# A change to a kernel

A Trainium2 kernel in Tile. Each change is traced through the code before it is run; then its result is given, and at the end why.

## The inputs

From the reference program:

~~~python
D_MODEL = 1024
BATCH = 1
SEQ = 1024
DEPTH = 2
CHUNK = 64
Q_BLOCK = 128
A_HEADS = 8
A_HEAD_DIM = 64
A_WIDTH = A_HEADS * A_HEAD_DIM
IDX_HEADS = 8
IDX_DIM = 64
TOPK_MAX = 256
B_WIDTH = 512
B_GROUPS = 8
SHORT_CONV = 3
C_WIDTH = 512
POOL_WINDOWS = (2, 4, 8, 16)
C_GROUPS = len(POOL_WINDOWS)
C_GROUP_DIM = C_WIDTH // C_GROUPS
D_HEADS = 8
D_NOPE = 64
D_ROPE = 32
D_V = 64
Q_LORA = 384
KV_LORA = 256
ROPE_BASE = 10000.0
D_FF = 2816
FFN_CONV = 3
LN_EPS = 1e-5
RMS_EPS = 1e-6
DN_ALPHA = (2 * DEPTH) ** 0.25
DN_BETA = (8 * DEPTH) ** -0.25
NEG = -1e30
EVEN_SIZES = (A_WIDTH, A_WIDTH, A_WIDTH, IDX_HEADS * IDX_DIM, IDX_DIM, IDX_HEADS,
              B_WIDTH, B_WIDTH, B_WIDTH)
EVEN_IN = sum(EVEN_SIZES)
EVEN_OUT = A_WIDTH + B_WIDTH
ODD_SIZES = (C_WIDTH, Q_LORA, KV_LORA, D_ROPE)
ODD_IN = sum(ODD_SIZES)
ODD_OUT = C_WIDTH + D_HEADS * D_V
N_EVEN = (DEPTH + 1) // 2
N_ODD = DEPTH // 2
kernel_name = "hybrid_streaming_dsa_shortconv_pool_mla"
~~~

The reference program's inputs, by name, type and shape:

~~~text
x: float32 [1, 1024, 1024]
c: float32 [1, 1024]
ada_w: float32 [2, 1024, 6144]
ada_b: float32 [2, 6144]
ln_mix_g: float32 [2, 1024]
ln_mix_b: float32 [2, 1024]
ln_ffn_g: float32 [2, 1024]
ln_ffn_b: float32 [2, 1024]
ev_w_in: float32 [1, 1024, 3656]
ev_conv_w: float32 [1, 3, 512]
ev_w_out: float32 [1, 1024, 1024]
od_w_in: float32 [1, 1024, 1184]
pool_w: float32 [1, 4, 128, 128]
pool_scale: float32 [1, 512]
q_norm_g: float32 [1, 384]
w_uq: float32 [1, 384, 768]
kv_norm_g: float32 [1, 256]
w_ukv: float32 [1, 256, 1024]
od_w_out: float32 [1, 1024, 1024]
ffn_w_up: float32 [2, 1024, 5632]
ffn_conv_w: float32 [2, 3, 5632]
ffn_w_down: float32 [2, 2816, 1024]
~~~

## The kernel

This version passes the check below. Parts that the changes do not touch are left out, as marked.

~~~python
import numpy as np
from contextlib import ExitStack
from copy import copy
from itertools import chain
import concourse.bass as bass
import concourse.tile as tile
from concourse import mybir
from concourse._compat import with_exitstack
F32 = mybir.dt.float32
F32R = mybir.dt.float32r
I32 = mybir.dt.int32
BF16 = mybir.dt.bfloat16
# ... lines 13 to 16 left out
P = 128
D = 1024
S = 1024
KD = D // P
HALF = 512
DEPTH = 2
D_FF = 2816
NPAIR = D_FF // P
GRP = NPAIR // 2
ALPHA = (2 * DEPTH) ** 0.25
LN_EPS = 1e-5
RMS_EPS = 1e-6
TOPK = 256
BIG = 1e30
LOWEST = -3e38
NEGMASK = -float(2 ** 100)
NH = 8
# ... lines 34 to 42 stand in the diff
    w = np.asarray(w)
    k = w.shape[0] // P
    return np.ascontiguousarray(
        w[:, cols].reshape(k, P, -1).transpose(1, 0, 2).reshape(P, -1)
    )
def _chan(v):
    v = np.asarray(v)
    return np.ascontiguousarray(v.reshape(-1, P).T)
def layout(inp):
    a = {}
    inp = {k: np.asarray(v) for k, v in inp.items()}
    a["xT"] = np.ascontiguousarray(inp["x"][0].T).reshape(KD, P, S)
    a["cT"] = _chan(inp["c"][0])
    a["ada_w"] = np.ascontiguousarray(
        inp["ada_w"].reshape(DEPTH, D, 6, KD, P).transpose(0, 2, 3, 4, 1)
    )
    a["c_row"] = np.ascontiguousarray(np.broadcast_to(inp["c"], (P, D)))
    a["ada_0"] = np.ascontiguousarray(
        inp["ada_w"][0, :, : 2 * D].reshape(KD, P, 2, KD, P).transpose(3, 1, 0, 2, 4)
    ).reshape(KD, P, KD, 2 * P)
    a["ada_b"] = _chan(inp["ada_b"])
    a["ln"] = np.concatenate(
        [_chan(inp[n]) for n in ("ln_mix_g", "ln_mix_b", "ln_ffn_g", "ln_ffn_b")], axis=1
    )
    r = np.arange
    w = inp["ev_w_in"][0]
# ... lines 69 to 75 left out
    a["w_ev"] = np.stack([_tiles(w, r(s, s + 128)) for s in starts])
    a["ev_conv"] = np.ascontiguousarray(
        inp["ev_conv_w"][0].reshape(3, 4, P).transpose(2, 1, 0)
    )
    a["w_evo"] = np.stack(
        [_tiles(inp["ev_w_out"][0], r(128 * i, 128 * i + 128)) for i in range(KD)]
    )
    w = inp["od_w_in"][0]
    a["w_od"] = np.stack([_tiles(w, r(128 * i, 128 * i + 128)) for i in range(9)])
    sw = np.concatenate([r(16, 32), r(0, 16)])
    a["w_kr"] = _tiles(w, np.concatenate([1152 + r(32), 1152 + sw]))
    a["pool_w"] = np.ascontiguousarray(inp["pool_w"][0])
    a["pool_s"] = _chan(inp["pool_scale"][0])
    a["lat_g"] = np.concatenate(
        [_chan(inp["q_norm_g"][0]), _chan(inp["kv_norm_g"][0])], axis=1
    )
    a["w_uq"] = np.stack(
        [
            _tiles(inp["w_uq"][0], np.concatenate([96 * h + r(96), 96 * h + 64 + sw]))
# ... lines 95 to 97 left out
    a["w_uk"] = np.stack(
        [
            _tiles(
                inp["w_ukv"][0],
                np.concatenate([256 * p + r(64), 256 * p + 128 + r(64)]),
# ... lines 103 to 106 left out
    a["w_uv"] = _tiles(
        inp["w_ukv"][0], np.concatenate([128 * h + 64 + r(64) for h in range(NH)])
    )
    a["w_odo"] = np.stack(
        [_tiles(inp["od_w_out"][0], r(128 * i, 128 * i + 128)) for i in range(KD)]
    )
    a["w_up"] = np.stack(
        [
            np.stack(
                [_tiles(inp["ffn_w_up"][l], r(128 * i, 128 * i + 128)) for i in range(2 * NPAIR)]
            )
            for l in range(DEPTH)
        ]
    )
    a["ffn_conv"] = np.stack(
        [
            np.ascontiguousarray(
                inp["ffn_conv_w"][l].reshape(3, 2 * NPAIR, P).transpose(2, 1, 0)
            )
            for l in range(DEPTH)
        ]
    )
    def pairs(w, k, d):
        k = np.concatenate([r(P * i, P * i + P) for i in k])
        return [
# ... lines 132 to 160 stand in the diff
    dist = -np.abs(p_ + 896 - j_).astype(f)
    dist = np.where((p_ < 64) & (j_ >= 960), f(-BIG), dist)
    a["c_dist"] = dist.astype(f)
    a["c_id"] = np.eye(P, dtype=f)
    blk = np.arange(2, 8)[None, :]
    limit = blk * 128 + 64 + 64 * (p_ >= 64)
    a["c_lim"] = np.concatenate([limit - (TOPK - 1), TOPK - (limit - (TOPK - 1))], axis=1).astype(f)
    a["c_bits"] = np.ascontiguousarray(
        np.broadcast_to(
            np.repeat((1 << np.arange(31)).astype(np.int32), 6)[None, :], (P, 31 * 6)
        )
    )
    slopes = np.array([2.0 ** (-(i + 1)) for i in range(NH)])
    a["c_qs"] = np.ascontiguousarray(
        np.repeat((64 ** -0.5 / slopes).reshape(4, 2), 64, axis=1).T.astype(f)
# ... lines 176 to 178 left out
    cs = np.concatenate([np.cos(ang), np.cos(ang), -np.sin(ang), np.sin(ang)], axis=0)
    a["c_rope"] = np.ascontiguousarray(
        np.concatenate([cs, 96 ** -0.5 * cs], axis=0).astype(f)
# ... lines 182 to 192 left out
def trunk(ctx, tc, t, out):
    nc = tc.nc
    V, A, G, T = nc.vector, nc.scalar, nc.gpsimd, nc.tensor
    def pool(name, bufs=1, side="left", space=None):
        if space is not None:
# ... lines 198 to 208 left out
    def defer(delay, fn):
        later.append((clock[0] + delay, len(later), fn))
        later.sort(key=lambda e: e[0])
    def tick():
        while later and later[0][0] <= clock[0]:
            later.pop(0)[2]()
    def drain():
        while later:
            later.pop(0)[2]()
    def load(dst, src, eng=None):
        (eng or nc.sync).dma_start(dst, src)
    def const(name, shape, dt=F32, src=None):
        c = cpool.tile(shape, dt, name=name)
        load(c, t[src or name])
# ... lines 223 to 230 left out
    def half(hf):
        return slice(hf * HALF, (hf + 1) * HALF)
    def split(hi, lo, src, lo_eng="dve"):
        A.copy(hi, src)
        (V if lo_eng == "dve" else G).tensor_tensor(lo, src, hi.bitcast(F32), ALU.subtract)
    def fetch(src, name):
        raw = wpool.tile([P, 1024], F32, tag="raw", name=f"raw_{name}", bufs=2)
        load(raw[:, : src.shape[-1]], src)
        return raw
    def divide(raw, n, name, lo_eng="dve"):
        hi = wpool.tile([P, 1024], F32R, tag="whi", name=f"whi_{name}")
        lo = wpool.tile([P, 1024], F32R, tag="wlo", name=f"wlo_{name}")
        split(hi[:, :n], lo[:, :n], raw[:, :n], lo_eng=lo_eng)
        return hi[:, :n], lo[:, :n]
    def weights(src, name, lo_eng="dve"):
        raw = fetch(src, name)
        with tc.high_priority(offset=AHEAD):
            return divide(raw, src.shape[-1], name, lo_eng)
    def mm3(ps, w, x, start, stop, more=False):
        (wh, wl), (xh, xl) = w, x
        T.matmul(ps, lhsT=wh, rhs=xh, start=start, stop=False, skip_group_check=more)
        T.matmul(ps, lhsT=wh, rhs=xl, start=False, stop=False, skip_group_check=more)
        T.matmul(ps, lhsT=wl, rhs=xh, start=False, stop=stop, skip_group_check=more)
        spend(3 * max(ps.shape[-1], 60) / 2400.0)
    def project(ps, w, m, xs):
        n = len(xs)
        for k in range(n):
            o = slice(k * m, (k + 1) * m)
            mm3(ps, (w[0][:, o], w[1][:, o]), xs[k], k == 0, k == n - 1)
        tick()
    ident = const("ident", [P, P], src="c_id")
    ones = wpool.tile([P, 1024], F32, tag="raw", name="ones", bufs=2)[:, :2]
# ... lines 263 to 265 left out
    cT = wpool.tile([P, 1024], F32, tag="raw", name="cT", bufs=2)[:, :KD]
    load(cT, t["cT"])
    ln = const("ln", [P, 8 * DEPTH * 4])
    cond = cpool.tile([P, KD], F32, name="cond")
    A.activation(cond, cT, AF.Silu)
# ... lines 271 to 274 left out
    mod = [cpool.tile([P, 6, KD], F32, name=f"mod{l}") for l in range(DEPTH)]
    def columns(hi, lo, n):
        ps = bank("cs")
        for j in range(n):
            for x in (hi, lo):
                T.matmul(
# ... lines 281 to 283 left out
                    start=x is hi,
                    stop=x is lo,
# ... lines 286 to 288 left out
    def bias_of(l, p):
        b = p.tile([P, 6, KD], F32, name=f"ada_b{l}", bufs=1)
        load(b, t["ada_b"][:, l * 48 : l * 48 + 48].rearrange("p (a b) -> p a b", b=KD))
# ... lines 292 to 297 left out
    class Modulation:
        def __init__(self, tp, bp, l, parts, n, bufs):
# ... lines 300 to 302 left out
            self.cond = tp.tile([P, D], F32, tag="cond", name=f"cond_row{l}", bufs=1)
            load(self.cond, t["c_row"])
            A.activation(self.cond, self.cond, AF.Silu)
            self.done = 0
        def step(self):
# ... lines 308 to 313 left out
            for e in range(D // n):
                o = slice(e * n, (e + 1) * n)
                raw = self.tp.tile([P, n], F32, tag="mod_raw", name="mod_raw", bufs=self.bufs)
# ... lines 317 to 332 left out
        f = cpool.tile([P, 4, KD], F32, tag="affine", name=name, bufs=2)
# ... lines 334 to 340 left out
    class Stream:
# ... lines 342 to 357 left out
        def row(self, tag, name, dt=F32):
            if tag == "mod_raw":
                return [self.rows.tile([P, HALF], dt, tag=tag, name=name, bufs=2) for _ in "01"]
            w = S + 2 if tag[0] == "u" else S
            x = self.rows.tile([P, w], dt, tag=tag, name=name, bufs=1 if tag == "cond" else 2)
            return [x[:, half(e)] for e in range(2)]
# ... lines 364 to 368 left out
        def xs(self, hf):
# ... lines 370 to 375 left out
    SQUARES = [(f"sq{e}", "ln_sq", 1) for e in range(2)] + [
        (tag, "ln_sq") for tag in ("sq", "sq", "xo", "xo", "h32", "h32")
    ]
    class Norm:
        def __init__(self, st, hf, gate, first=False, r=None):
# ... lines 381 to 390 left out
        def tile(self, tag, name, bufs=None):
            n = self.c.stop - self.c.start
            return self.st.tmp.tile([P, HALF], F32, tag=tag, name=name, bufs=bufs)[:, :n]
        def residual(self, dt, ps):
            xa = self.st.tmp.tile([P, HALF], F32, tag="xa", name="xa")
            if self.first:
                load(xa, t["xT"][dt, :, half(self.hf)])
                G.tensor_scalar(xa, xa, ALPHA, 0.0, ALU.mult, ALU.add)
            else:
                load(xa, xa_dram[self.hf, dt])
            self.r[dt] = self.st.r.tile([P, HALF], F32, tag="r", name="r")
            self.gated(dt, ps, xa)
        def more(self, dt, ps):
            self.gated(dt, ps, self.r[dt])
# ... lines 405 to 409 left out
        def add(self, n, order=range(KD)):
# ... lines 411 to 417 left out
        def mean(self):
# ... lines 419 to 422 left out
            if self.end:
                self.sq = []
                for dt in range(KD):
                    V.tensor_tensor(r[dt], r[dt], mean, ALU.subtract)
                    self.sq.append(self.tile(*SQUARES[dt]))
# ... lines 428 to 473 left out
    class Early:
# ... lines 475 to 479 left out
        def fetch(self):
            if not self.steps:
                return
            hf, dt = self.steps.pop(0)
            raw = self.pool.tile([P, 1024], F32, tag="raw", name=f"raw_{self.wsrc}_e", bufs=2)
            load(raw[:, :HALF], t[self.wsrc][dt][:, self.k0 * P : (self.k0 + 4) * P])
            load(raw[:, HALF:], t["xT"][dt, :, half(hf)] if self.first else xa_dram[hf, dt])
            self.loaded.append((hf, dt, raw))
        def prepare(self):
            if not self.loaded:
                return
            hf, dt, raw = self.loaded.pop(0)
            hi = wpool.tile([P, 1024], F32R, tag="whi", name=f"whi_{self.wsrc}_e")
            lo = wpool.tile([P, 1024], F32R, tag="wlo", name=f"wlo_{self.wsrc}_e")
            split(hi[:, :HALF], lo[:, :HALF], raw[:, :HALF])
            if self.first:
                G.tensor_scalar(raw[:, HALF:], raw[:, HALF:], ALPHA, 0.0, ALU.mult, ALU.add)
            self.ready.append((hf, dt, raw, hi, lo))
        def product(self):
            if self.ready:
                hf, dt, raw, hi, lo = self.ready[0]
                self.ps = bank("early")
                project(self.ps, (hi, lo), P, self.xs)
        def store(self):
            if self.ready:
                hf, dt, raw, hi, lo = self.ready.pop(0)
                xa, ps = raw[:, HALF:], self.ps
                V.scalar_tensor_tensor(xa, ps, self.gate[:, dt : dt + 1], xa, ALU.mult, ALU.add)
                load(xa_dram[hf, dt], xa)
        def stages(self):
            self.fetch()
            yield
            yield
            while self.loaded or self.ready:
                if self.loaded[0][1] == 0:
                    self.xs = []
                    yield from self.ysplit(self.loaded[0][0], self.xs)
                self.prepare()
                self.fetch()
                yield
                yield
                self.product()
# ... lines 522 to 524 left out
    def out_proj(st, wsrc, k0, ysplit, gate, f, first):
        for hf in range(2):
            ks = range(8) if hf else range(k0, k0 + 4)
            xs = ysplit(hf, ks)
            nm = Norm(st, hf, gate, first and hf)
            for dt in range(KD):
                src = t[wsrc][dt][:, ks[0] * P : (ks[-1] + 1) * P]
                w = weights(src, f"{wsrc}_{hf}_{dt}", lo_eng="pool" if hf else "dve")
                ps = bank("oproj")
                project(ps, w, P, xs)
                nm.residual(dt, ps)
# ... lines 536 to 538 left out
    class Ffn:
        def __init__(self, l, st, gate, f, dst, between):
# ... lines 541 to 543 left out
            with ExitStack() as s:
                self.bp = s.enter_context(pool(f"blk{l}", bufs=12))
                self.taps = self.bp.tile([P, 2 * NPAIR, 3], F32, name=f"taps{l}", bufs=1)
                load(self.taps, t["ffn_conv"][l])
                self.t2, self.t3, self.t4 = ([self.block(e) for _ in range(4)] for e in "234")
                self.cv = s.enter_context(pool(f"cv{l}", bufs=2))
# ... lines 550 to 552 left out
                with ExitStack() as f:
                    self.fx = f.enter_context(pool(f"fx{l}", bufs=2, space=PSUM))
                    with ExitStack() as u:
                        self.tmp = u.enter_context(pool(f"up{l}"))
                        self.strassen()
                    with ExitStack() as u:
                        self.tmp = u.enter_context(pool(f"dn{l}"))
# ... lines 560 to 564 left out
        def activate(self, pr, hf, us):
            y = []
            for n, (c, u) in enumerate(zip((pr, NPAIR + pr), us)):
                y.append(self.cv.tile([P, HALF], F32, tag=f"cv{n}", name="cv"))
# ... lines 569 to 576 left out
            return lambda eng=None: load(self.z[pr, :, half(hf)], y[0], eng)
        def plain(self):
            l, st = self.l, self.st
            with ExitStack() as s:
# ... lines 581 to 584 left out
                for hf in range(2):
                    xs = st.xs(hf)
                    if hf:
                        self.sums()
                    for pr in range(PLAIN):
                        last = hf and pr == PLAIN - 1
                        w, ps = [], []
                        for n in range(2):
                            c = pr + n * NPAIR
                            w.append(weights(t["w_up"][l, c], f"up{l}_{hf}_{c}", "pool" if hf else "dve"))
                            ps.append(bank("up"))
                            if not last:
                                self.part(ps[n], w[n], xs, PAIRED if hf else range(KD))
                        if last:
                            for ks in (range(4), range(4, 8)):
                                for n in range(2):
                                    self.part(ps[n], w[n], xs, ks)
                                if ks[0] == 0:
                                    self.first_sum()
                        us = []
                        for n in range(2):
# ... lines 606 to 610 left out
                            us.append(u)
# ... lines 612 to 614 left out
                        else:
                            self.stores.append(store)
        def part(self, ps, w, xs, ks):
            for n, k in enumerate(ks):
                o = slice(k * P, (k + 1) * P)
                mm3(
                    ps, (w[0][:, o], w[1][:, o]), xs[k],
                    n == 0 and k == 0, n == len(ks) - 1 and k == KD - 1,
                )
            tick()
        def sums(self):
            st = self.st
            self.t1 = []
            for k in range(4):
                b11, b21 = (st.tmp.tile([P, HALF], F32, tag="h32", name="blk") for _ in range(2))
                b12, b22 = st.kept[k], st.kept[k + 4]
                b = st.t[0].bitcast(F32)
                G.tensor_tensor(b11, b[:, 0, k], b[:, 1, k], ALU.add)
                G.tensor_tensor(b21, b[:, 0, k + 4], b[:, 1, k + 4], ALU.add)
                t1 = st.tmp.tile([P, HALF], F32, tag=("xa", "acc")[k // 2], name="t1")
                V.tensor_tensor(t1, b12, b11, ALU.subtract)
                V.tensor_tensor(b12, b22, b12, ALU.subtract)
                V.tensor_tensor(b22, b22, t1, ALU.subtract)
                G.tensor_tensor(b21, b21, b22, ALU.subtract)
                for dst, src in ((self.t2, b22), (self.t3, b12), (self.t4, b21)):
                    x = dst[k]
                    split(x[:, 0], x[:, 1], src, "pool" if dst is self.t4 else "dve")
                self.t1.append(t1)
        def first_sum(self):
            b = self.st.t[1]
            for k in range(4):
                split(b[:, 0, k], b[:, 1, k], self.t1[k])
        def room(self):
            for tag in ("cond", "mod_raw", "rawg", "rawg", "u0", "u0", "u1", "u1"):
                self.st.row(tag, "room")
            self.tmp.tile([P, HALF], F32R, tag="wh", name="room", bufs=4)
            self.tmp.tile([P, HALF], F32, tag="s", name="room", bufs=2)
        def fetch(self, n):
            if n >= NPAIR:
                self.fetch_down(n - NPAIR)
                return
            with tc.high_priority(offset=AHEAD):
                v = fetch(t["w_up"][self.l, n], f"upv{self.l}_{n}")
                if n == PLAIN:
                    g = fetch(t["w_up"][self.l, NPAIR + n], f"upg{self.l}_{n}")
                else:
                    g = self.st.rows.tile([P, 1024], F32, tag="rawg", name="rawg", bufs=2)
# ... lines 662 to 685 stand in the diff
                    hi = wpool.tile([P, 1024], F32R, tag="whi", name=f"whi_{name}s{self.l}_{n}")
                    lo = wpool.tile([P, 1024], F32R, tag="wlo", name=f"wlo_{name}s{self.l}_{n}")
                    split(hi[:, c1], lo[:, c1], s1)
                    G.tensor_tensor(s2, s1, v[:, c0], ALU.subtract)
                    split(hi[:, c0], lo[:, c0], s2)
                    G.tensor_tensor(g[:, c0], v[:, c0], g[:, c0], ALU.subtract)
                    G.tensor_tensor(v[:, c1], v[:, c1], s2, ALU.subtract)
                    self.w = {
                        "a11": (a[0][:, c0], a[1][:, c0]), "a12": (a[0][:, c1], a[1][:, c1]),
                        "s2": (hi[:, c0], lo[:, c0]), "s1": (hi[:, c1], lo[:, c1]),
                    }
                if step != 0:
                    self.w["s3"] = small(g[:, c0], "s3")
                    self.w["a22"] = small(g[:, c1], "a22")
                    self.w["s4"] = small(v[:, c1], "s4")
        def product(self, ps, w, b, start):
            n = len(b)
            for k in range(n):
                o = slice(k * P, (k + 1) * P)
                mm3(
                    ps, (w[0][:, o], w[1][:, o]), b[k], start and k == 0, k == n - 1,
                    more=not start,
                )
            tick()
        def strassen(self):
            l, st, tmp = self.l, self.st, self.tmp
            t2, t3, t4 = ([(x[:, 0], x[:, 1]) for x in y] for y in (self.t2, self.t3, self.t4))
            b11, b21 = st.xs(0)[:4], st.xs(0)[4:]
            t1, b22 = st.xs(1)[:4], st.xs(1)[4:]
            first, second = slice(2, HALF + 2), slice(HALF + 2, S + 2)
            product = self.product
            def out(dst, ps, add=False):
                with tc.high_priority(offset=AHEAD):
                    if add:
                        V.tensor_tensor(dst, ps, dst, ALU.add)
                    else:
                        A.copy(dst, ps)
            def inputs():
                return [
# ... lines 725 to 730 stand in the diff
            self.fetch(PLAIN + 1)
            for store in self.stores:
                store()
            self.stores = []
            prev = None
            def finish_gate(prev):
                x, z, w, u, pr = prev
                product(x, w["a22"], t4, False)
                out(u[1][:, first], x)
            def finish_value(prev):
                x, z, w, u, pr = prev
                product(z, w["s4"], b22, False)
                out(u[0][:, second], z, True)
                for hf in range(2):
                    self.activate(pr, hf, [e[:, hf * HALF : (hf + 1) * HALF + 2] for e in u])()
            for n in range(PLAIN, NPAIR):
                w = self.w
                u = u if n == PLAIN else inputs()
                end = n == NPAIR - 1
                x = self.fx.tile([P, HALF], F32, tag="x", name="up")
                product(x, w["a11"], b11, True)
                out(u[0][:, first], x)
                y = bank("up")
                product(y, w["a12"], b21, True)
                for e in u:
# ... lines 756 to 784 stand in the diff
                prev = x, z, w, u, n
# ... lines 786 to 836 stand in the diff
                for e, x in enumerate(self.st.row(tag, "r")):
                    load(x, xa_dram[hf, d + 4 * e])
# ... lines 839 to 857 stand in the diff
                product(x, w["a22"], b["t4"], False)
                self.add(0, d + 4, x)
            def finish_value(prev):
# ... lines 861 to 959 stand in the diff
                nm = Norm(self.st, hf, self.gate, r=self.res[hf])
                parts = [nm]
                if hf and last:
# ... lines 963 to 973 stand in the diff
    def ffn(l, st, gate, f, dst, between=None):
        Ffn(l, st, gate, f, dst, between)
    class Unit:
        def __init__(self, tmp, psum, i, scores_fn, peak_fn, weigh_fn, v_fn, out_fn):
            self.tmp, self.psum, self.i, self.w = tmp, psum, i, (i + 1) * P
            self.scores_fn, self.peak_fn, self.weigh_fn = scores_fn, peak_fn, weigh_fn
            self.v_fn, self.out_fn = v_fn, out_fn
        def scores(self):
            n = S if self.i >= 4 else HALF
            self.ps = self.psum.tile([P, n], F32, tag=f"s{n}", name="s", bufs=1)
            self.scores_fn(self.ps)
        def peak(self):
# ... lines 986 to 998 left out
        def normalise(self):
            pr = self.pr[:, : self.w]
            G.tensor_scalar(pr, pr, self.rs, 0.0, ALU.mult, ALU.add)
        def transpose(self):
            self.pt = []
            for c in range(0, self.i + 1, 4):
# ... lines 1005 to 1011 left out
                self.pt.append(pt[:, : m * P])
        def evacuate(self):
            for c, pt in enumerate(self.pt):
                n = pt.shape[-1]
                ph = self.tmp.tile([P, HALF], F32R, tag="ph", name="ph", bufs=3)
                pl = self.tmp.tile([P, HALF], F32R, tag="pl", name="pl", bufs=3)
                split(ph[:, :n], pl[:, :n], pt)
                self.pt[c] = (ph, pl)
        def values(self):
            self.yps = self.psum.tile([P, P], F32, tag="y", name="yps", bufs=1)
            vh, vl = self.v_fn()
            for j in range(self.i + 1):
                ph, pl = self.pt[j // 4]
                o = slice((j % 4) * P, (j % 4) * P + P)
                mm3(
# ... lines 1027 to 1031 left out
    def pipeline(units, tasks):
# ... lines 1033 to 1035 left out
        with tc.manual_schedule(engines={E.Activation, E.DVE, E.Pool}):
            k = 0
            while k < n + 6 or active:
# ... lines 1039 to 1048 left out
                active = [g for g in active if next(g, g) is None]
# ... lines 1050 to 1052 left out
                tick()
                k += 1
    def scores(ps, i, qhl, khl, rows):
        qc = slice(i * P, (i + 1) * P)
        w = (i + 1) * P
        for c in range(0, w, HALF):
            e = min(c + HALF, w)
            mm3(
# ... lines 1061 to 1066 left out
    def stack(dst, src, c, scale=None):
        for n in range(2):
            own, rest = slice(64 * n, 64 * n + 64), slice(64 - 64 * n, 128 - 64 * n)
            A.copy(dst[n][own, c], src[own])
            V.tensor_tensor(dst[n][rest, c], src[own], dst[n][own, c].bitcast(F32), ALU.subtract)
    def scores2(ps, i, q, kh, kl, rows):
        qc = slice(i * P, (i + 1) * P)
# ... lines 1074 to 1094 left out
    tmp = ipx.enter_context(pool("idxtmp", bufs=2, side="right"))
# ... lines 1096 to 1103 left out
    def start_load(k):
        raw = tmp0.tile([P, KD, 2 * P], F32, tag="ada0", name="ada0")
        load(raw, t["ada_0"][k])
        x = tmp.tile([P, S], F32, tag="rl", name="x")
        load(x, t["xT"][k], A)
        acc = tmp0.tile([P, 2 * P], F32, tag="acc0", name="acc0", bufs=2)
        V.tensor_scalar(acc, raw[:, 0], cond[:, 0:1], None, ALU.mult)
        for j in range(1, KD):
            V.scalar_tensor_tensor(acc, raw[:, j], cond[:, j : j + 1], acc, ALU.mult, ALU.add)
        hi = tmp0.tile([P, 2 * P], F32R, tag="hi0", name="hi0", bufs=2)
        lo = tmp0.tile([P, 2 * P], F32R, tag="lo0", name="lo0", bufs=2)
        split(hi, lo, acc)
        return x, hi, lo
    def start_mod(k, x, hi, lo):
        ps = columns(hi, lo, 2)
        for part in range(2):
            set_mod(0, part, slice(k, k + 1), ps[:, part : part + 1], bias0)
        A.activation(x, x, AF.Identity, bias=mod[0][:, 0, k : k + 1], scale=mod[0][:, 1, k : k + 1])
        for hf in range(2):
            split(h.t[hf][:, 0, k], h.t[hf][:, 1, k], x[:, half(hf)], "pool")
    w_first = [None] * 3
    first = [
# ... lines 1126 to 1130 left out
        for n, m, ps in first:
# ... lines 1132 to 1159 left out
    for hf in range(2):
        c = half(hf)
        ps = first[0][2][:, c]
# ... lines 1163 to 1173 left out
        for hf in range(2):
# ... lines 1175 to 1181 left out
    for _ in more_queries(2):
        pass
    ps = bank("wit")
# ... lines 1185 to 1190 left out
        return tmp.tile([P, S], F32, tag=tag, name=tag)
    class Projections:
# ... lines 1193 to 1200 left out
        def steps(self):
# ... lines 1202 to 1204 left out
            at = {"q": 20, "k": 24, "v": 4, "cg": 12, "xb": 16, "bg": 8}
            src = [t["w_ev"][at[nm] + m] for nm, m in kinds]
# ... lines 1207 to 1298 left out
    tmp = prj.enter_context(pool("prj", bufs=1, side="right"))
# ... lines 1300 to 1308 left out
    class Rows:
# ... lines 1310 to 1320 left out
        def exclude(self, j):
            _, d, w = self.blk[j]
# ... lines 1323 to 1326 left out
        def setup(self):
# ... lines 1328 to 1339 left out
            _, _, w = self.blk[2]
# ... lines 1341 to 1345 left out
        def signs(self):
            _, d, w = self.blk[2]
# ... lines 1348 to 1366 left out
        def step_up(self):
            _, d, w = self.blk[2]
# ... lines 1369 to 1399 left out
    for _ in range(LEAD):
# ... lines 1401 to 1432 left out
        for _ in products:
# ... lines 1434 to 1439 left out
    with ExitStack() as s:
        pp = s.enter_context(pool("pair", bufs=2, side="right"))
        tmp = s.enter_context(pool("att", bufs=3, side="right"))
        psum = s.enter_context(pool("att_ps", space=PSUM))
        pairs = {}
        def prepare(m):
            shapes = (("q", [P, S]), ("k", [P, S]), ("v", [P, 8, P]))
            for nm, shape in shapes:
                pairs[m, nm] = tuple(
                    pp.tile(shape, F32R, tag=nm + e, name=nm + e) for e in "hl"
                )
            for hf in range(2):
                c, r = half(hf), slice(4 * hf, 4 * hf + 4)
                for nm, o in (("q", c), ("k", c), ("v", r)):
                    src = {"q": q32[:, m, c], "k": k32[:, m, c]}.get(nm)
                    if src is None:
                        src = v32[:, r, m * P : (m + 1) * P]
                    hi, lo = pairs[m, nm]
                    split(hi[:, o], lo[:, o], src)
                    if m:
                        yield
# ... lines 1461 to 1490 left out
        early = Early("w_evo", 4, mod[0][:, 2], True, ysplit, wpool)
        for _ in prepare(0):
# ... lines 1493 to 1501 left out
    with ExitStack() as s:
        yp = s.enter_context(pool("ysp"))
        def ysplit(hf, ks):
            xs = []
# ... lines 1506 to 1516 left out
        for _ in range(3):
# ... lines 1518 to 1541 left out
    def rotate(dst, ps, a0, rtab0, c, tmp, tag1, tag2):
        t1 = tmp.tile([P, HALF], F32, tag=tag1, name="rot1", bufs=2)
        t2 = tmp.tile([P, HALF], F32, tag=tag2, name="rot2", bufs=1) if tag2 else h.spare("rot2")
# ... lines 1545 to 1549 left out
    with ExitStack() as s:
        tmp = s.enter_context(pool("odprj", bufs=1))
# ... lines 1552 to 1575 left out
        for hf in range(2):
            c = half(hf)
            xs = h.xs(hf)
# ... lines 1579 to 1639 left out
    with ExitStack() as s:
        vp = s.enter_context(pool("mlav", side="right"))
        pp = s.enter_context(pool("mlap", bufs=2, side="right"))
        tmp = s.enter_context(pool("mlat", bufs=2, side="right"))
# ... lines 1644 to 1740 left out
        def ysplit(hf, xs):
            for k in range(4):
                src = ycp.tile([P, HALF], F32, tag="ycl", name="ycl")
# ... lines 1744 to 1748 left out
        early = Early("w_odo", 0, mod[1][:, 2], False, ysplit, ycp)
# ... lines 1750 to 1755 left out
    with ExitStack() as s:
        yp = s.enter_context(pool("ysp2"))
        def ysplit2(hf, ks):
            xs = []
            for k in ks:
                src = yp.tile([P, HALF], F32, tag="ydl", name="ydl", bufs=6)
# ... lines 1762 to 1767 left out
    last = cpool.tile([P, 4, KD], F32, tag="affine", name="last", bufs=2)
# ... lines 1769 to 1791 left out
~~~

## The check

Each version is built for the chip and then run in the instruction-level simulator with its race detector on. The run must end, and the outputs must be finite and agree with the reference within bounds. A version can fail by a data race, a semaphore race, a deadlock, NaN or inf, wrong values, a read of memory that it has not written, or a refusal by the build. The simulator fills memory that was never written with NaN and refuses most reads of bytes that still belong to an earlier tile. Tile gives a tile its slot at its first write; tiles of one tag take their slots in the order in which the code first writes them, while other ready work may be reordered; a deadlock over slots is found when the kernel is built.

## Change 1, to the kernel above

~~~diff
--- before.py
+++ after.py
@@ -34,9 +34,16 @@
 AHEAD = 600
 PAIRED = (0, 4, 1, 5, 2, 6, 3, 7)
 PLAIN = 4
-GROUPS = ((0, 1, 2), (3, 4, 5), (6, 7, 8))
-REST = (9, 10)
+UNITS = [
+    (n % 4, range(*k))
+    for n, k in enumerate(
+        [(0, 1), (0, 2), (0, 3), (0, 3), (1, 4), (2, 5), (3, 6), (3, 6), (4, 7), (5, 8), (6, 8), (6, 8), (7, 8)]
+    )
+]
+REST = (8, 9, 10)
 SETS = ("b11", "b21", "b22", "t2", "t1", "t3", "t4")
+USED = ("b11", "b21", "t2", "t1", "t3", "t4", "b22")
+POOLED = ("t3", "t4")
 FILL = (1.4, 1.6)
 LEAD = 2
 def _tiles(w, cols):
@@ -132,29 +139,16 @@
             _tiles(w[o : o + GRP * P][k], r(P * e, P * e + P))
             for e in (d, d + 4) for o in (0, GRP * P)
         ]
-    a["w_dn"] = np.stack(
-        [
-            np.stack(
-                [
-                    np.stack(
-                        [
-                            np.concatenate(pairs(inp["ffn_w_down"][l], k, d), axis=1)
-                            for d in range(4)
-                        ]
-                    )
-                    for k in GROUPS
-                ]
-            )
-            for l in range(DEPTH)
-        ]
-    )
-    a["w_dr"] = np.stack(
-        [
-            np.stack(
-                [np.concatenate(pairs(inp["ffn_w_down"][l], REST, d), axis=1) for d in range(4)]
-            )
-            for l in range(DEPTH)
-        ]
+    a["w_dn"], a["w_dr"] = (
+        np.stack(
+            [
+                np.concatenate(
+                    [x for d, k in blocks for x in pairs(inp["ffn_w_down"][l], k, d)], axis=1
+                )
+                for l in range(DEPTH)
+            ]
+        )
+        for blocks in (UNITS, [(d, REST) for d in range(4)])
     )
     f = np.float32
     p_, j_ = np.arange(P)[:, None], np.arange(S)[None, :]
@@ -662,24 +656,29 @@
                     load(g, t["w_up"][self.l, NPAIR + n])
             self.raw = v, g
         def fetch_down(self, n):
-            if n < 4 * len(GROUPS):
-                w = t["w_dn"][self.l, n // 4, n % 4]
-                m = w.shape[-1] // 2
+            if n < len(UNITS):
+                m = 2 * P * len(UNITS[n][1])
+                o = sum(4 * P * len(k) for _, k in UNITS[:n])
                 with tc.high_priority(offset=AHEAD):
                     self.raw = [
-                        fetch(w[:, e * m : (e + 1) * m], f"dn{e}{self.l}_{n}") for e in range(2)
+                        fetch(t["w_dn"][self.l][:, o + e * m : o + (e + 1) * m], f"dn{e}{self.l}_{n}")
+                        for e in range(2)
                     ]
-        def prepare(self, n, name, m=HALF, step=None):
+        def prepare(self, n, name, step=None):
             (v, g), tmp = self.raw, self.tmp
+            size = HALF if name == "up" or step == 0 else 3 * P
+            m = HALF if name == "up" else P * len(UNITS[n][1])
             def small(src, name):
-                hi, lo = (tmp.tile([P, m], F32R, tag=f"w{e}", name=f"w{e}", bufs=4) for e in "hl")
+                hi, lo = (
+                    tmp.tile([P, size], F32R, tag=f"w{e}", name=f"w{e}", bufs=4)[:, :m] for e in "hl"
+                )
                 split(hi, lo, src)
                 return hi, lo
             c0, c1 = slice(0, m), slice(m, 2 * m)
-            with tc.high_priority(offset=AHEAD if m == HALF else 600):
+            with tc.high_priority(offset=AHEAD):
                 if step != 1:
-                    few = 1 if step is None and m < HALF else 2
-                    s = [tmp.tile([P, m], F32, tag="s", name="s", bufs=few) for _ in range(few)]
+                    few = 2 if size == HALF else 1
+                    s = [tmp.tile([P, size], F32, tag="s", name="s", bufs=few)[:, :m] for _ in range(few)]
                     s1, s2 = s[0], s[-1]
                     G.tensor_tensor(s1, g[:, c0], g[:, c1], ALU.add)
                     a = divide(v, 2 * m, f"{name}a{self.l}_{n}")
@@ -725,6 +724,8 @@
                     st.rows.tile([P, S + 2], F32, tag=f"u{n}", name="u", bufs=2) for n in range(2)
                 ]
             self.room()
+            self.slots()
+            self.res = [[None] * KD for _ in range(2)]
             u = inputs()
             self.fetch(PLAIN)
             self.prepare(PLAIN, "up")
@@ -756,29 +757,28 @@
                     V.memset(e[:, 0:2], 0.0)
                 out(u[0][:, first], y, True)
                 if end:
-                    self.operands(0, slice(0, 7))
+                    self.operands(0)
                 if prev:
                     finish_gate(prev)
                 product(x, w["s2"], t2, False)
                 out(u[0][:, second], x)
                 if end:
-                    self.prepare(0, "dn", P * len(GROUPS[0]), 0)
+                    self.prepare(0, "dn", 0)
                 else:
                     self.prepare(n + 1, "up")
                     self.fetch(n + 2)
                 if n == NPAIR - 2:
-                    self.open_group(0)
-                    self.inputs(0, st.row("cond", "z") + st.row("mod_raw", "z"))
-                    self.inputs(1, st.row("rawg", "z") + st.row("rawg", "z"))
+                    self.inputs(0, st.row("rawg", "z") + st.row("rawg", "z"))
+                    self.residual(0, "cond", "mod_raw")
                 if prev:
                     finish_value(prev)
                 if end:
-                    self.inputs(2, st.row("u0", "z") + st.row("u1", "z"))
+                    self.inputs(1, st.row("u0", "z") + st.row("u1", "z"))
                 z = bank("up")
                 product(z, w["s1"], t1, True)
                 if end:
-                    self.operands(1, slice(0, 7))
-                    self.operands(2, slice(0, 2))
+                    self.residual(1, "rawg", "rawg")
+                    self.operands(1)
                 product(x, w["s3"], t3, False)
                 out(u[1][:, second], x)
                 out(u[1][:, second], z, True)
@@ -786,51 +786,34 @@
                 if self.between is not None:
                     self.between(st.rows, self.tmp, n - PLAIN)
             finish_gate(prev)
-            self.operands(2, slice(2, 7))
-            self.res = [[None] * KD for _ in range(2)]
-            self.residual(0, "cond", "mod_raw")
-            self.residual(1, "rawg", "rawg")
             finish_value(prev)
             drain()
         def slots(self):
-            st = self.st
-            a, b = ([x[:, :, k] for k in range(KD)] for x in st.t)
-            t2, t3, t4 = ([x for x in y] for y in (self.t2, self.t3, self.t4))
-            early = [(x, True) for x in a]
-            return early + [(x, False) for x in t2 + b[:4] + t3 + t4 + b[4:]]
-        def open_group(self, g):
+            a, b = ([x[:, :, k] for k in range(KD)] for x in self.st.t)
+            x = a + self.t2 + b[:4] + self.t3 + self.t4 + b[4:]
             n = len(SETS)
-            if g == 0:
-                self.free, self.gone = self.slots(), []
-                self.sets = None
-                take = [self.free.pop(0) for _ in range(3 * n)]
-                jobs = [take[n * k : n * k + n] for k in range(3)]
-            else:
-                self.gone = [x for e in self.use for x in self.sets[e]]
-                first = self.free
-                jobs = [first, self.gone[0 : 2 * n : 2], self.gone[1 : 2 * n : 2]]
-                self.free = self.gone[2 * n :]
-            self.k = GROUPS[g]
-            self.next = {e: [jobs[k][i] for k in range(3)] for i, e in enumerate(SETS)}
-            self.raws = [None] * 3
-        use = ("b11", "b21", "t2", "t1", "t3", "t4", "b22")
+            self.room_k = [x[n * k : n * k + n] for k in range(4)]
+            self.at, self.raws = {}, {}
+            self.first_room = a[-1]
         def inputs(self, k, raw):
             self.raws[k] = raw
+            self.at[k] = dict(zip(SETS, self.room_k[k % 4]))
+            self.room_k[k % 4] = [self.at[k][e] for e in USED]
             with tc.high_priority(offset=AHEAD):
                 for n in range(4):
-                    load(raw[n], self.z[self.k[k] + n // 2 * GRP, :, half(n % 2)])
+                    load(raw[n], self.z[k + n // 2 * GRP, :, half(n % 2)])
                 G.tensor_tensor(raw[1], raw[3], raw[1], ALU.subtract)
-        def operands(self, k, which):
+        def operands(self, k, which=slice(0, 7)):
             b11, t3, b21, b22 = self.raws[k]
             src = {"b11": b11, "b21": b21, "b22": b22, "t2": b11, "t1": b22, "t3": t3, "t4": b21}
-            with tc.high_priority(offset=0):
+            with tc.high_priority(offset=AHEAD):
                 for e in SETS[which]:
-                    x = self.next[e][k][0]
-                    split(x[:, 0], x[:, 1], src[e])
+                    x = self.at[k][e]
+                    split(x[:, 0], x[:, 1], src[e], "pool" if e in POOLED else "dve")
                     if e == "b11":
-                        V.tensor_tensor(b11, t3, b11, ALU.add)
+                        G.tensor_tensor(b11, t3, b11, ALU.add)
                     elif e == "b22":
-                        V.tensor_tensor(b22, b22, b11, ALU.subtract)
+                        G.tensor_tensor(b22, b22, b11, ALU.subtract)
                         G.tensor_tensor(b21, b21, b11, ALU.subtract)
         def residual(self, d, *tags):
             for hf, tag in enumerate(tags):
@@ -839,19 +822,16 @@
                     self.res[hf][d + 4 * e] = x
         def add(self, hf, dt, ps):
             r = self.res[hf][dt]
-            with tc.high_priority(offset=600):
+            with tc.high_priority(offset=2 * AHEAD):
                 V.scalar_tensor_tensor(r, ps, self.gate[:, dt : dt + 1], r, ALU.mult, ALU.add)
         def down(self):
             l, st, tmp, product = self.l, self.st, self.tmp, self.product
-            zx = [self.cv.tile([P, HALF], F32, tag=f"cv{n % 2}", name="zx") for n in range(4)]
-            zx += [tmp.tile([P, HALF], F32, tag="zx", name="zx", bufs=4) for _ in range(4)]
-            def ring(n):
-                zx.extend(zx[:n])
-                del zx[:n]
-                return zx[-n:]
-            m = P * len(GROUPS[0])
-            self.prepare(0, "dn", m, 1)
+            raws = [[self.cv.tile([P, HALF], F32, tag=f"cv{n % 2}", name="zx") for n in range(4)]]
+            raws.append([tmp.tile([P, HALF], F32, tag="zx", name="zx", bufs=4) for n in range(4)])
+            self.prepare(0, "dn", 1)
             self.fetch_down(1)
+            self.inputs(2, raws[1])
+            self.operands(2)
             prev = None
             def finish_gate(prev):
                 x, z, w, b, d = prev
@@ -861,99 +841,79 @@
                 x, z, w, b, d = prev
                 product(z, w["s4"], b["b22"], False)
                 self.add(1, d, z)
-            for n in range(4 * len(GROUPS)):
-                g, d = divmod(n, 4)
-                if d == 0:
-                    self.sets = self.next
+            for n, (d, ks) in enumerate(UNITS):
                 w = self.w
-                b = {e: [(x[:, 0], x[:, 1]) for x, _ in self.sets[e]] for e in SETS}
+                b = {e: [(x[:, 0], x[:, 1]) for x in (self.at[k][e] for k in ks)] for e in SETS}
                 x = self.fx.tile([P, HALF], F32, tag="x", name="dn")
+                new = {1: 3, 4: 4, 5: 5, 6: 6, 8: 7}.get(n)
+                if new:
+                    self.operands(new, slice(0, 5))
                 product(x, w["a11"], b["b11"], True)
                 self.add(0, d, x)
                 y = bank("dn")
                 product(y, w["a12"], b["b21"], True)
                 self.add(0, d, y)
-                if d == 3:
-                    self.ahead(g + 1, 0)
                 if prev:
                     finish_gate(prev)
                 product(x, w["s2"], b["t2"], False)
                 self.add(1, d, x)
-                if n + 1 < 4 * len(GROUPS):
-                    self.prepare(n + 1, "dn", m)
+                if n + 1 < len(UNITS):
+                    self.prepare(n + 1, "dn")
                     self.fetch_down(n + 2)
+                if prev:
+                    finish_value(prev)
+                if new:
+                    self.operands(new, slice(5, 7))
+                coming = {0: 3, 3: 4, 4: 5, 5: 6, 7: 7}.get(n)
+                if coming:
+                    self.inputs(coming, raws[(coming + 1) % 2])
                 if n == 0:
                     self.residual(2, "u0", "u1")
                     self.residual(3, "u0", "u1")
-                if d == 2:
-                    self.more(g + 1, ring)
-                if d == 3:
-                    self.ahead(g + 1, 1)
-                if prev:
-                    finish_value(prev)
-                if d == 0:
-                    self.begin(g + 1, ring)
                 z = bank("dn")
                 product(z, w["s1"], b["t1"], True)
                 self.add(1, d + 4, z)
-                if d == 3:
-                    self.ahead(g + 1, 2)
                 product(x, w["s3"], b["t3"], False)
                 self.add(1, d + 4, x)
-                if d == 3:
-                    self.ahead(g + 1, 3)
+                self.left_over(n, raws)
                 prev = x, z, w, b, d
             finish_gate(prev)
-            self.left_over(1, ring)
             finish_value(prev)
-        def begin(self, g, ring):
-            if g < len(GROUPS):
-                self.open_group(g)
-                self.inputs(0, ring(4))
-                self.operands(0, slice(0, 7))
-                return
-            self.gone = [x for e in self.use for x in self.sets[e]]
-            room = [x for x, early in self.free + self.gone if not early]
-            self.room_x, self.room_w = (room[:4], room[12:16]), room[4:12]
-            self.x = [None, None]
-            self.left_over(0, ring)
-        def more(self, g, ring):
-            if g < len(GROUPS):
-                for k in (1, 2):
-                    self.inputs(k, ring(4))
-                return
-            self.left_weights(0)
-        def ahead(self, g, step):
-            if g < len(GROUPS):
-                if step == 0:
-                    for e in range(3):
-                        for k in (1, 2):
-                            self.operands(k, slice(e, e + 1))
-                elif step < 3:
-                    for k in (1, 2):
-                        self.operands(k, slice(2 + step, 3 + step))
-                else:
-                    for e in (5, 6):
-                        for k in (1, 2):
-                            self.operands(k, slice(e, e + 1))
-                return
-            if step < 3:
-                self.left_weights(step + 1)
-        def left_over(self, hf, ring):
-            raw = ring(4)
-            self.x[hf] = []
+            self.left_inputs(1, self.room_k[3], raws)
+        def left_over(self, n, raws):
+            if n == 9:
+                self.left_x, self.left_w = [None, None], {}
+                self.left_inputs(0, self.room_k[0], raws)
+            elif n == 10:
+                self.left_weights(0, self.room_k[1])
+            elif n == 12:
+                self.left_weights(2, self.room_k[2])
+        def left_inputs(self, hf, room, raws):
+            raw = raws[0] + raws[1]
+            self.left_x[hf] = []
             with tc.high_priority(offset=AHEAD):
                 for n, k in enumerate(REST + tuple(e + GRP for e in REST)):
                     load(raw[n], self.z[k, :, half(hf)])
-                    x = self.room_x[hf][n]
+                    x = room[n]
                     split(x[:, 0], x[:, 1], raw[n])
-                    self.x[hf].append((x[:, 0], x[:, 1]))
-        def left_weights(self, p):
-            with tc.high_priority(offset=AHEAD):
-                raw = fetch(t["w_dr"][self.l, p], f"dr{self.l}_{p}")
-                for e in range(2):
-                    x = self.room_w[2 * p + e]
-                    split(x[:, 0], x[:, 1], raw[:, half(e)])
+                    self.left_x[hf].append((x[:, 0], x[:, 1]))
+        def left_weights(self, d, room):
+            room = [x for x in room if x is not self.first_room]
+            m = 2 * P * len(REST)
+            for n in range(4):
+                e = d + n // 2 + n % 2 * 4
+                o = (2 * (d + n // 2) + n % 2) * m
+                xs = room[3 * (n // 2) : 3 * (n // 2) + 3]
+                with tc.high_priority(offset=AHEAD):
+                    raw = fetch(t["w_dr"][self.l][:, o : o + m], f"dr{self.l}_{e}")
+                    x, y = xs[n % 2 * 2], xs[1]
+                    split(x[:, 0], x[:, 1], raw[:, :HALF])
+                    c = slice(n % 2 * 2 * P, n % 2 * 2 * P + 2 * P)
+                    split(y[:, 0, c], y[:, 1, c], raw[:, HALF:m])
+                self.left_w[e] = [
+                    (z[:, 0, i * P : i * P + P], z[:, 1, i * P : i * P + P])
+                    for z, i in [(x, i) for i in range(4)] + [(y, n % 2 * 2 + i) for i in range(2)]
+                ]
         def rest(self):
             last = self.dst is not None
             for hf in range(2):
@@ -963,11 +923,12 @@
                     parts = [nm.part(slice(o, o + 256)) for o in (0, 256)]
                     parts[1].end = True
                 for p in parts:
+                    x = [(h[:, p.c], l[:, p.c]) for h, l in self.left_x[hf]]
                     for n, dt in enumerate(PAIRED):
-                        w = self.room_w[n]
                         ps = bank("dn")[:, : p.c.stop - p.c.start]
-                        x = [(h[:, p.c], l[:, p.c]) for h, l in self.x[hf]]
-                        self.product(ps, (w[:, 0], w[:, 1]), x, True)
+                        for k, w in enumerate(self.left_w[dt]):
+                            mm3(ps, w, x[k], k == 0, k == len(x) - 1)
+                        tick()
                         p.more(dt, ps)
                         p.add(n, PAIRED)
                     p.finish(self.f(), None if last else self.st, self.dst)
~~~

### Trace

1. The diff, in its order.
- Constants: `GROUPS` becomes `UNITS`, 13 pairs (d, range). `REST` goes from two values to three. `USED` and `POOLED` are new.
- `layout`: `w_dn` and `w_dr` become flat [DEPTH, 128, width].
- `fetch_down`, `prepare`: column offsets, tags `raw`, `wh`, `wl`, `s`.
- `strassen`: `slots()` and `self.res` come early. Inputs 0 move to `rawg` and inputs 1 to `u0`/`u1`; residual 0 goes to `cond`/`mod_raw` and residual 1 to `rawg`, both inside the loop.
- `slots`, `inputs`, `operands`: four rooms of seven split slots, reused by `k % 4`. Some work moves to Pool.
- `add`: only the priority changes.
- `down`: a rolling schedule over `UNITS`, with `raws` as two fixed lists of four tiles.
- `left_over`, `left_inputs`, `left_weights`, `rest`: three left-over pairs, six k blocks, weights packed three slots per two outputs.

2. Do the units cover each product once? With d = n % 4:
- d0 has units 0, 4, 8, 12: {0}, {1,2,3}, {4,5,6}, {7}.
- d1 has {0,1}, {2,3,4}, {5,6,7}.
- d2 and d3 have {0,1,2}, {3,4,5}, {6,7}.

Each covers 0..7. `D_FF // P` is 22, so `GRP` is 11, and `REST` adds 8, 9, 10. All 11 pairs are covered.

3. Layout against fetch. `pairs` gives four blocks of 128·len(k) columns, ordered e=d then e=d+4, each with o=0 then o=GRP·P. A unit is 4·P·len wide, as in `o = sum(4 * P * len(k) ...)`. Half e starts at o+e·m, m = 2·P·len. Unit 0 has m=256; unit 2 has m=768, within raw's 1024. The last unit starts at 31·512=15872 and ends at 16384, which is 32·512. In `prepare`, m=P·len puts `c0`, `c1` on the two o blocks. This closes.

4. Does `prepare` change tile sizes within a tag? In the up pool, `size` is HALF for "up" and for step 0, with `few` 2, as `room` has it. In the dn pool `size` is 384, `few` is 1, and `wh`/`wl` keep bufs=4. With one `s` tile, s1 and s2 are the same bytes: `split(hi[:, c1], lo[:, c1], s1)` comes before `G.tensor_tensor(s2, s1, v[:, c0], ...)`, so the overwrite follows the read. The old call had m=384 with the same counts, so neither pool grows.

5. The rooms. `x = a + t2 + b[:4] + t3 + t4 + b[4:]` has 8+4·5=28 entries, four sevens:
- room 0: a0..a6
- room 1: a7, t2 (4), b0, b1
- room 2: b2, b3, t3 (4), t4[0]
- room 3: t4[1..3], b4..b7

Are they dead when written? At n=21 `operands(0)` follows `product(x, w["a11"], b11, True)` and the b21 product, the last reads of a. `operands(1)` follows `product(x, w["s2"], t2, False)` and `product(z, w["s1"], t1, True)`, so t2, b0, b1 are dead. `operands(2)` stands in `down`, after the last `finish_gate` (t4) and `finish_value` (b22). Room 3 comes later still.

6. Do z rows exist before their loads? `inputs(0)` at n=20 reads z[0] and z[11], and z[11] was stored by `finish_value` in iteration 12. `inputs(1)` reads 1 and 12. The left-overs read up to 21, after `finish_value(prev)` and `drain()`.

7. Row tiles. At n=20, `prepare(21)` reads the last g in `rawg` before `st.row("rawg", "z")` takes both slots. At n=21 `operands(0)` reads them before `residual(1, "rawg", "rawg")`. For u0 the slots run u(20), u(21), z of inputs 1, residual 2, residual 3. The first z takes u(20)'s slot after `finish_value(prev)` has read it; residuals 2 and 3 take u(21)'s and z's, which come free after the final one and after `operands(1)`. No wait points forward.

8. Could `residual(0, "cond", "mod_raw")` at n=20 block `between`? These tiles now live until `rest`, while `Modulation` takes `mod_raw` through `tp`, and `between` still runs at n=20 and 21. If a step allocated there, it would wait for `rest`, and a `self.f()` that needs its result would close a cycle. The step count and the body of `between` are left out. The old code also took both tags at n=20, but released them at n=21, so that does not close the question. It stays a residual deadlock risk.

9. Rotation in `down`. `inputs(4)` at n=3 maps b11, b21, b22, t2, t1, t3, t4 of k=4 onto b11, b21, t2, t1, t3, t4, b22 of k=0. At n=4, before `finish_gate(prev)`, `operands(4, slice(0, 5))` writes the first five. Unit 3 has issued all those products, and its pending reads are t4 and b22. `slice(5, 7)` writes exactly these two after `finish_value(prev)`. For 5 over 1 at n=5 the last reader is unit 4; for 6 over 2 at n=6, unit 5; for 7 over 3 at n=8, unit 7. All fit.

10. Are the new sets ready? Set 3 is written at n=1 and read at n=4; set 4 at n=4, read at 5; set 5 at n=5, read at 6; set 6 at n=6, read at 8; set 7 at n=8, read at 9. `b` may be built before a write since it holds views only.

11. Raw lists. `inputs(3)` takes raws[0], 4 takes raws[1], 5 raws[0], 6 raws[1], 7 raws[0]. Each follows the operands of the previous user: 3 at n=1 before 5 at n=4; 4 at n=4 before 6 at n=5; 5 at n=5 before 7 at n=7. Splitting `operands` in two is safe, because every in-place update happens at b11 or b22, inside the first slice.

12. Arithmetic and engines. T2=(B22−B12)+B11, T1=B22−T2 and T4=B21−T2 are kept. The Pool additions read and write SBUF only; the Trainium skill's GPSIMD page bars PSUM, and no PSUM operand moved there. Its warning about consecutive Pool instructions concerns partitions that another core wrote; these operands keep their partitions.

13. Left-overs. At n=9 room 0 holds k=4, last read by unit 8, whose finish ran in n=9. At n=10 room 1 holds k=5, last read by unit 9. At n=12 room 2 holds k=6, last read by unit 11. Room 3 is used after the last `finish_value`. Does hf=0's `finish` overwrite something hf=1 needs? If it writes `st.t[0]`, only a slots are lost: `left_x[0]` is already consumed, and a7 is kept out of the weights by `x is not self.first_room`, where the same object travels through the dict and list. Room 1 then has exactly six.

14. Packing. d=0 gives e = 0, 4, 1, 5 and offsets 0, 768, 1536, 2304; d=2 ends at 6144, the full width. The x slot takes four blocks, and y takes two at columns 0 or 256; `(y, n % 2 * 2 + i)` reads those. The order 8, 9, 10, 19, 20, 21 matches `REST + tuple(e + GRP ...)`. All eight keys are filled, and `mm3` starts at k=0 and stops at 5.

15. The `raw` tag. `fetch_down(12)` at n=10 precedes `left_weights(0, ...)`. Its two tiles are freed by `prepare(12)` at n=11, which needs nothing from the left-over weights. No cycle. The last fetch is guarded by `n < len(UNITS)`.

16. Weighing. No certain fault was met. The riskiest new access is the overwrite of a set while the previous unit still has t4 and b22 to read; `self.room_k[k % 4] = [self.at[k][e] for e in USED]` with the 5/2 split closes it. What remains is the longer hold of `cond` and `mod_raw` against unprinted `between` code. The forecast is a pass.

Verdict before the run: it passes the check (chance of passing: 77 in 100).

### Result

The version passed the check.

## Why change 1 passed

A near version deadlocked:

~~~text
DeadlockException: Deadlock detected!
Tile last_18164 (needed by I-18165, InstTensorCopy from kernel.py::1730) is waiting for a slot of tag 'affine' of pool 'const' (bufs=2); all of that tag's slots are held by ff0_12490, fm1_17499.
Tile wh_11997 (needed by I-11999, InstTensorCopy from kernel.py::228) is waiting for a slot of tag 'wh' (without tag= or offset=, a tile's tag is its name) of pool 'dn0' (bufs=4); all of that tag's slots are held by wh_11867, wh_11871, wh_11989, wh_11993.
Tile raw_dn10_11_12003 (needed by I-12004, InstDMACopy from kernel.py::213) is waiting for a slot of tag 'raw' of pool 'w' (bufs=2); all of that tag's slots are held by raw_dn00_10_11875, raw_dn00_11_12001.
[cut]
~~~

From that version to this one:

~~~diff
--- before.py
+++ after.py
@@ -882,10 +882,10 @@
             self.left_inputs(1, self.room_k[3], raws)
         def left_over(self, n, raws):
-            if n == 8:
+            if n == 9:
                 self.left_x, self.left_w = [None, None], {}
                 self.left_inputs(0, self.room_k[0], raws)
-            elif n == 9:
+            elif n == 10:
                 self.left_weights(0, self.room_k[1])
-            elif n == 11:
+            elif n == 12:
                 self.left_weights(2, self.room_k[2])
         def left_inputs(self, hf, room, raws):
~~~

The weakest place is when the left-over operands take over rooms of live sets. `left_over` runs at the end of iteration n, while unit n still owes `finish_gate` and `finish_value`, which read `t4` and `b22` in iteration n+1. Room 0 (k=4) is last read by unit 8, room 1 (k=5) by unit 9 and room 2 (k=6) by unit 11. `n == 9`, `n == 10` and `n == 12` therefore come after those finishes.

The near version ran each one iteration early. At n=9 `left_weights(0, self.room_k[1])` rewrote k=5's `t4` and `b22` before unit 9's finishes, which then had to wait for its splits. These need `raw` slots, queued behind `raw_dn10_11_12003`. That tile waits for `raw_dn00_10_11875`, which `prepare(10)` frees only after splitting s4 into `wh_11997`. The `wh` slot it needs is likely unit 9's a22, released by `finish_gate(9)`: a cycle. The message names the tiles; their roles follow from the code. `last_18164` is likely a consequence.

The early n=8 and n=11 calls would also have overwritten pending operands, likely giving wrong values; not run separately. The deciding rule comes from the code: a slot of a room may be rewritten only after its last reader is issued. The slot rule comes from the message.

On a chip. No chip run of this version is shown, and a pass in the simulator leaves that open.

The trace in hindsight. The forecast was right. Step 13 decided it, placing the room 0, 1 and 2 takeovers after the finishes of units 8, 9 and 11; step 15 checked the `raw` queue that closed the near version's cycle. Neither said that moving one iteration earlier would join them. 

Step 8 rested on left-out lines, the body of `between`; the pass settles that doubt for the build: holding `cond` and `mod_raw` longer makes no deadlock. Step 13's remark on `finish` writing `st.t[0]` was conditional, also on left-out code. Step 16 ranked the 5/2 split of the sets first; the near run shows the left-over takeover was at least as fragile.

To carry over. When deferred products read a buffer one iteration late and freed rooms are refilled from a small staging tag, check each refill against the deferred reads, and follow the staging and weight slots for a cycle through them.
